# A change to a kernel

A Trainium2 kernel in raw Bass. Each change is traced through the code before it is run; then its result is given, and at the end why.

## The inputs

From the reference program:

~~~python
D_MODEL = 1024
BATCH = 1
SEQ = 512
DEPTH = 1
GDN_HEADS = 8
GDN_HEAD_DIM = 128
GDN_WIDTH = GDN_HEADS * GDN_HEAD_DIM
CONV_WIDTH = 4
GDN_CHUNK = 64
FOX_HEADS = 16
FOX_HEAD_DIM = 64
FOX_WIDTH = FOX_HEADS * FOX_HEAD_DIM
FOX_BLOCK = 128
D_FF = -(-8 * D_MODEL // (3 * 256)) * 256
EPS = 1e-6
IN_SPLITS = (
    GDN_WIDTH, GDN_WIDTH, GDN_WIDTH,
    GDN_WIDTH,
    GDN_HEADS, GDN_HEADS,
    FOX_WIDTH, FOX_WIDTH, FOX_WIDTH,
    FOX_HEADS,
    FOX_WIDTH,
    D_MODEL, D_MODEL,
)
D_IN = sum(IN_SPLITS)
kernel_name = "hybrid_gdn_fox_gated_merge"
_drawn_inputs = setup_inputs
def setup_inputs(seed: int = 0) -> dict:
    key = jax.random.key(seed)
    ks = jax.random.split(key, 20)
    f32 = jnp.float32
    def dense(k, fan_in, fan_out):
        return jax.random.normal(k, (DEPTH, fan_in, fan_out), f32) * fan_in ** -0.5
    def gain(k, n):
        return 1.0 + 0.02 * jax.random.normal(k, (DEPTH, n), f32)
    x = jax.random.normal(ks[0], (BATCH, SEQ, D_MODEL), f32)
    dt = jnp.exp(jax.random.uniform(ks[5], (DEPTH, GDN_HEADS), f32,
                                    minval=np.log(1e-3), maxval=np.log(1e-1)))
    return {
        "x": x,
        "norm_mix_w": gain(ks[1], D_MODEL),
        "w_in": dense(ks[2], D_MODEL, D_IN),
        "conv_w": jax.random.normal(ks[3], (DEPTH, CONV_WIDTH, 3 * GDN_WIDTH), f32) * CONV_WIDTH ** -0.5,
        "a_log": jnp.log(jax.random.uniform(ks[4], (DEPTH, GDN_HEADS), f32, minval=1.0, maxval=16.0)),
        "dt_bias": dt + jnp.log(-jnp.expm1(-dt)),
        "gdn_norm_w": gain(ks[6], GDN_HEAD_DIM),
        "fox_f_bias": jax.random.uniform(ks[7], (DEPTH, FOX_HEADS), f32, minval=1.0, maxval=4.0),
        "w_branch_a": dense(ks[8], GDN_WIDTH, D_MODEL),
        "w_branch_b": dense(ks[9], FOX_WIDTH, D_MODEL),
        "w_out": dense(ks[10], D_MODEL, D_MODEL),
        "norm_ffn_w": gain(ks[11], D_MODEL),
        "w_gate": dense(ks[12], D_MODEL, D_FF),
        "w_up": dense(ks[13], D_MODEL, D_FF),
        "w_down": dense(ks[14], D_FF, D_MODEL),
        "norm_final_w": 1.0 + 0.02 * jax.random.normal(ks[15], (D_MODEL,), f32),
    }
def setup_inputs(seed=0):
    import zlib
    import numpy as np
    out = dict(_drawn_inputs(seed))
    spreads = {}
    factors = {'norm_mix_w': 4.354, 'gdn_norm_w': 8.0, 'norm_ffn_w': 13.378, 'norm_final_w': 8.189}
    for name, (base, spread) in spreads.items():
        noise = np.random.default_rng([zlib.crc32(name.encode()), seed]).standard_normal(out[name].shape)
        drawn = base * np.exp(spread * noise) if base else spread * noise
        out[name] = __import__('jax').numpy.asarray(drawn.astype(out[name].dtype))
    for name, factor in factors.items():
        out[name] = (out[name] * factor).astype(out[name].dtype)
    return out
~~~

## The kernel

This version passes the check below. Parts that the changes do not touch are left out, as marked.

~~~python
from contextlib import ExitStack
import concourse.bass as bass
from concourse import mybir
ALU = mybir.AluOpType
ACT = mybir.ActivationFunctionType
F32 = mybir.dt.float32
F32R = mybir.dt.float32r
BF16 = mybir.dt.bfloat16
P = 128
EPS = 1e-6
NEG = -1e30
def hybrid_block(nc, x, norm_mix_w, w_in, conv_w, a_log, dt_bias, gdn_norm_w, fox_f_bias, w_branch_a,
                 w_branch_b, w_out, norm_ffn_w, w_gate, w_up, w_down, norm_final_w, out):
    _, T, D = x.shape
    DK = gdn_norm_w.shape[1]
    H = a_log.shape[1]
    FH = fox_f_bias.shape[1]
    FD = D // FH
    TAPS = conv_w.shape[1]
    F = w_gate.shape[2]
    C = P
    TT, KT, FT = T // P, D // P, F // P
    NCONV = 3 * H
    assert (T, KT, DK, H, FH, FD, TAPS) == (512, 8, P, 8, 16, 64, 4) and FT % 2 == 0
    W = H * DK
    GZ, GA = 3 * W, 4 * W
    FQ = GA + 2 * H
    FK, FV, FF = FQ + D, FQ + 2 * D, FQ + 3 * D
    FO = FF + FH
    MA, MB = FO + D, FO + 2 * D
    UNIT = KT * P
# ... lines 32 to 38 left out
    NMIX, NFFN, GNW = TAPS * NCONV, TAPS * NCONV + KT, TAPS * NCONV + 2 * KT
    NPRM = GNW + 1
    cum_dram = nc.dram_tensor("cum_dram", [FH, T], F32).ap()
    gate_dram = nc.dram_tensor("gate_dram", [3, KT, P, T], F32).ap()
    GATES = (GZ, MA, MB)
    FILL = 6
    with ExitStack() as ctx:
        def sem(name):
            return ctx.enter_context(nc.semaphore(name))
        def keep(name, shape, dt=F32):
            return ctx.enter_context(nc.sbuf_tensor(name, shape, dt))
        h_hi = keep("h_hi", [P, KT, T], F32R)
        h_lo = keep("h_lo", [P, KT, T], F32R)
        raw = keep("raw", [P, 4, UNIT])
# ... lines 53 to 57 left out
        after = keep("after", [P, P])
# ... lines 59 to 61 left out
        ident_b = keep("ident_b", [P, P], BF16)
        mask_b = keep("mask_b", [P, P], BF16)
        half_neg = keep("half_neg", [P, 2 * H])
        prm = keep("prm", [P, NPRM])
        gate = keep("gate", [P, 2, T])
        tmp = keep("tmp", [P, 2, T])
        ss = keep("ss", [P, TT])
        ms = keep("ms", [P, TT])
        rstd = keep("rstd", [P, TT])
        with ExitStack() as part:
            def sb(name, shape, dt=F32):
                return part.enter_context(nc.sbuf_tensor(name, shape, dt))
            x_nat = sb("x_nat", [P, TT, D])
            xn = sb("xn", [P, TT, D])
# ... lines 76 to 79 left out
        with ExitStack() as part:
            def sb(name, shape, dt=F32):
                return part.enter_context(nc.sbuf_tensor(name, shape, dt))
# ... lines 83 to 89 left out
            E = sb("E", [P, H, C])
            L = sb("L", [P, H, C])
# ... lines 92 to 97 left out
            S = sb("S", [P, H, DK])
# ... lines 99 to 108 left out
            cum = sb("cum", [FH, T])
# ... lines 110 to 123 left out
        with ExitStack() as part:
            def sb(name, shape, dt=F32):
                return part.enter_context(nc.sbuf_tensor(name, shape, dt))
# ... lines 127 to 132 left out
            NS = TT * (TT + 1) // 2 * P
# ... lines 134 to 146 left out
        with ExitStack() as part:
            def sb(name, shape, dt=F32):
                return part.enter_context(nc.sbuf_tensor(name, shape, dt))
            y_hi = sb("y_hi", [P, KT, T], F32R)
            y_lo = sb("y_lo", [P, KT, T], F32R)
            gin = sb("gin", [P, 2, 2, T])
        with ExitStack() as part:
            def sb(name, shape, dt=F32):
                return part.enter_context(nc.sbuf_tensor(name, shape, dt))
            with ExitStack() as inner:
                xn2 = inner.enter_context(nc.sbuf_tensor("xn2", [P, TT, D], F32))
# ... lines 158 to 160 left out
        x_res = mixT[:, :, :].rearrange("p (t a) n -> p t (a n)", t=TT)
        back = tmp
        ps = ctx.enter_context(nc.psum_tensor("ps", [P, 8, 512], F32))
        x_loaded = [sem(f"x_loaded{t}") for t in range(TT)]
# ... lines 165 to 169 left out
        unit_done = sem("unit_done")
        consts_ready = sem("consts_ready")
        prm_turned = sem("prm_turned")
        prm_ready = sem("prm_ready")
        sq_summed = sem("sq_summed")
        ms_ready = sem("ms_ready")
        rstd_ready = sem("rstd_ready")
        x_scaled = sem("x_scaled")
        x_turned = sem("x_turned")
        h_high = sem("h_high")
        h_low = sem("h_low")
        wsm_zero = sem("wsm_zero")
        wsm_high = sem("wsm_high")
# ... lines 183 to 186 left out
        gate_sums = sem("gate_sums")
        gexp_ready = sem("gexp_ready")
        cum_taken = sem("cum_taken")
        cum_stored = sem("cum_stored")
        conv_seed = sem("conv_seed")
        conv_tap = sem("conv_tap")
# ... lines 193 to 282 left out
        out_added = sem("out_added")
# ... lines 284 to 288 left out
        down_taken = sem("down_taken")
        down_turned = sem("down_turned")
        down_added = sem("down_added")
        fin_ready = sem("fin_ready")
        stored = sem("stored")
        LEAD = {conv_bank: 4, fill_taken: 2, gate_stored[0]: 16, gate_stored[1]: 16, ab_mul: 4, out_taken: 4,
# ... lines 295 to 299 left out
        def led(s, n):
            return n + LEAD[s]
        block = ctx.enter_context(nc.Block())
        def heads(t):
            return t.unsqueeze(2).broadcast_to([P, t.shape[1], C])
        def half(t, q):
            return t[:, 4 * q:4 * q + 4, :]
        def banks(b, n=1):
            return ps[:, b:b + n, :]
        def half_bank(b):
            return ps[:, b, 0:256].rearrange("p (h c) -> p h c", h=4)
        def odd(t, n):
            if len(t.shape) == 3:
                return t.rearrange("p h (r two s) -> p h r two s", two=2, s=2 << n)[:, :, :, 1, :]
            return t.rearrange("p (r two s) -> p r two s", two=2, s=2 << n)[:, :, 1, :]
        def odd_like(t, n):
            return t.rearrange("p (r s) -> p r s", s=2 << n)
        def bank4(b):
            return ps[:, b, :].rearrange("p (h c) -> p h c", h=4)
        TASKS = [(h, b) for h in range(2) for b in range(TT)]
        START = [h * NS + b * (b + 1) // 2 * P for h, b in TASKS]
        @block.sync
        def _(sp):
# ... lines 323 to 329 left out
            def col_tile(wt, col):
                return wt[0].rearrange("(k p) n -> p k n", p=P)[:, :, bass.ds(col, P)]
            def load(q, r, src, first=False):
                if not first:
                    sp.wait_ge(w_low, 4 * q + r - 3)
                sp.dma_start(raw[:, r, :].rearrange("p (k n) -> p k n", n=src.shape[2]), src)\
                    .then_inc(w_loaded[r], 16)
# ... lines 337 to 384 left out
            for t in range(TT):
                sp.wait_ge(fin_ready, t + 1)
                sp.dma_start(y_tiles[:, t, :], x_res[:, t, :]).then_inc(stored, 16)
            sp.wait_ge(stored, 16 * TT)
        @block.gpsimd
        def _(pool):
# ... lines 391 to 400 left out
            pool.wait_ge(consts_ready, 9)
            def select(t, pattern, base, cm, op, fill):
                return pool.affine_select(out=t, in_=t, compare_op=op, fill=fill, base=base, pattern=pattern,
                                          channel_multiplier=cm)
# ... lines 405 to 412 left out
            for n in range(5):
# ... lines 414 to 417 left out
                select(v, [[2 * s, P // (2 * s)], [0, s]], s - 1, -1, ALU.is_ge, 0.0).then_inc(consts_ready, 1)
            def power(dst, src, n):
                return pool.tensor_tensor(dst, src, half_neg[:, 0:n], ALU.pow)
            def low_part(q, r):
                pool.wait_ge(w_high, 4 * q + r + 1)
                pool.tensor_tensor(w_lo[:, r % 2, :], raw[:, r, :], w_hi[:, r % 2, :], ALU.subtract)\
                    .then_inc(w_low, 1)
            def units(first, n):
                with pool.Fori(0, n) as i:
                    for r in range(4):
                        low_part(i + first, r)
            def row_norms(n):
                for t in range(TT):
                    pool.wait_ge(ms_ready, TT * n + t + 1)
                    power(rstd[:, t:t + 1], ms[:, t:t + 1], 1).then_inc(rstd_ready, 1)
            row_norms(0)
            units(QKV0, NCONV // 4)
            low_part(GATE0, 0)
            low_part(GATE0, 1)
            with pool.Fori(0, TT // 2) as i:
                for c2 in range(2):
                    c = i * 2 + c2
                    def ahead(u):
                        n = c2 * FILL + u + 2
                        low_part(i * 3 + (GATE0 + n // 4), n % 4)
# ... lines 443 to 448 left out
                    pool.wait_ge(E_masked, c + 1)
                    pool.wait_ge(row_step, c * 3 + 2)
                    pool.tensor_tensor(Eb[:, :, :], E[:, :, :], heads(bn2[:, :]), ALU.mult).then_inc(Eb_ready, 1)
                    ahead(1)
                    ahead(2)
                    ahead(3)
                    ahead(4)
                    pool.wait_ge(osc_step, c * 4 + 3)
                    power(osc[:, :], oss[:, :], H).then_inc(osc_pow, 1)
                    ahead(5)
            low_part(FOX0, 2)
            low_part(FOX0, 3)
            units(FOX0 + 1, FFN0 - FOX0 - 1)
            row_norms(1)
            units(FFN0, DOWN0 + FT // 4 - FFN0)
            for r in range(2):
# ... lines 465 to 467 left out
        def _(act):
            def high_part(q, r, first=False):
                act.wait_ge(w_loaded[r], 16 * q + 16)
                if not first:
                    act.wait_ge(unit_done, 4 * q + r - 1)
                act.activation(w_hi[:, r % 2, :], raw[:, r, :], ACT.Copy).then_inc(w_high, 1)
            def high_ahead(q, r):
                high_part(q if r < 2 else q + 1, (r + 2) % 4)
            def squares(src, dst, loaded=None):
                for t in range(TT):
                    if loaded:
                        act.wait_ge(loaded[t], 16)
                    act.activation(dst[:, t, :], src[:, t, :], ACT.Square,
                                   accum_out=ss[:, t:t + 1]).then_inc(sq_summed, 1)
            def norm_high(n, col):
                for k in range(KT):
                    act.wait_ge(x_turned, KT * n + k + 1)
                    act.activation(h_hi[:, k, :], ps[:, k % 4, :], ACT.Copy,
                                   scale=prm[:, col + k:col + k + 1]).then_inc(h_high, 1)
            squares(x_nat, xn, x_loaded)
            act.wait_ge(prm_turned, 1)
            act.activation(prm[:, :], ps[:, 7, 0:NPRM], ACT.Copy).then_inc(prm_ready, 1)
            high_part(0, 0, True)
            high_part(0, 1, True)
            act.wait_ge(prm_ready, 1)
            norm_high(0, NMIX)
            def conv(q, r, first=False):
                high_ahead(q, r)
                act.wait_ge(unit_done, 4 * q + r + 1)
                if not (first and r < 2):
                    act.wait_ge(conv_out, 4 * q + r - 1)
                act.activation(cv[:, r % 2, :], ps[:, r, :], ACT.Copy,
                               scale=prm[:, bass.ds(4 * q + (3 * NCONV + r), 1)]).then_inc(conv_seed, 1)
                act.wait_ge(conv_tap, 12 * q + 3 * r + 3)
                act.activation(qkv[:, bass.ds(4 * q + r, 1), :], cv[:, r % 2:r % 2 + 1, :], ACT.Silu)\
                    .then_inc(conv_out, 1)
            for r in range(4):
                conv(0, r, True)
            act.wait_ge(small_unit, 1)
            act.activation(smT, ps[0:32, 4, :], ACT.Copy).then_inc(small_copied, 1)
            for r in range(4):
                conv(1, r)
# ... lines 510 to 512 left out
                    act.wait_ge(gate_exp, 1)
                    act.activation(gabs[:, :, :], gabs[:, :, :], ACT.Exp, scale=-1.0).then_inc(gate_exp, 1)
                    act.activation(gb[:, :, :], gb[:, :, :], ACT.Exp, scale=-1.0).then_inc(gate_exp, 1)
                    act.activation(alog[:, :], alog[:, :], ACT.Exp).then_inc(gate_exp, 1)
                    act.wait_ge(gate_exp, 2)
                    act.activation(gabs[:, :, :], gabs[:, :, :], ACT.Ln, bias=1.0).then_inc(gate_exp, 1)
            with act.Fori(2, NCONV // 4) as i:
                for r in range(4):
                    conv(i, r)
            act.wait_ge(gate_sums, 2)
            act.activation(gexp[:, :, :], ps[:, 5, 0:3 * TT * H].rearrange("p (a n) -> p a n", a=3),
                           ACT.Exp).then_inc(gexp_ready, 1)
            act.activation(cum[:, :], ps[0:FH, 6, :], ACT.Copy).then_inc(cum_taken, 1)
            act.wait_ge(cum_taken, 1)
            act.dma_start(cum_dram, cum[:, :]).then_inc(cum_stored, 16)
            act.wait_ge(conv_out, NCONV)
            def chunk(i, c2):
                c = i * 2 + c2
                cols = bass.ds(c * C, C)
                def fill_done(u):
                    n = c2 * FILL + u
                    q, r = i * 3 + (GATE0 + n // 4), n % 4
                    high_ahead(q, r)
                    act.wait_ge(unit_done, 4 * q + r + 1)
                    s = gate_stored[u % 2]
                    act.wait_ge(s, led(s, c * (16 * FILL // 2) + 16 * (u // 2)))
                    act.activation(gate[:, u % 2, :], ps[:, 6 + u % 2, :], ACT.Copy if u >= 2 else ACT.Silu)\
                        .then_inc(fill_taken, 1)
                    act.wait_ge(fill_taken, led(fill_taken, c * FILL + u + 1))
                    act.dma_start(gate_dram[u // 2, bass.ds(c * 2 + u % 2, 1)].rearrange("a p n -> p (a n)"),
                                  gate[:, u % 2, :]).then_inc(s, 16)
                act.wait_ge(of_turned, led(of_turned, c * 2))
                act.activation(kS[:, :, :], qkv[:, H:2 * H, cols], ACT.Copy).then_inc(staged, 1)
                act.activation(qS[:, :, :], qkv[:, 0:H, cols], ACT.Copy).then_inc(staged, 1)
                for h in range(H):
                    act.wait_ge(k_turned, c * 2 + h // 4 + 1)
                    act.activation(junk[:, h, :], bank4(2 + h // 4)[:, h % 4, :], ACT.Square,
                                   accum_out=ksum[:, H + h:H + h + 1]).then_inc(squared, 1)
                for h in range(H):
                    act.wait_ge(q_turned, c * 2 + h // 4 + 1)
                    act.activation(of[:, h, :], bank4(h // 4)[:, h % 4, :], ACT.Square,
                                   accum_out=ksum[:, h:h + 1]).then_inc(squared, 1)
                fill_done(0)
                act.wait_ge(D_done, c * 2 + 2)
# ... lines 557 to 559 left out
                for a in range(2):
                    act.wait_ge(Z_turned, c * 2 + a + 1)
                    act.activation(half(Zm, a), bank4(4 + a), ACT.Copy).then_inc(Z_ready, 1)
                for a in range(2):
                    act.wait_ge(qk_turned, c * 2 + a + 1)
                    act.activation(half(qkT, a), bank4(a), ACT.Copy).then_inc(qkT_ready, 1)
                fill_done(2)
                for n in range(5):
                    for a in range(2):
                        act.wait_ge(T_turned, c * 10 + 2 * n + a + 1)
                        act.activation(half(Tm, a), bank4(4 + a), ACT.Copy).then_inc(T_ready, 1)
                for a in range(2):
                    act.wait_ge(Y_done, c * 12 + 10 + a + 1)
                    act.activation(half(Yn, a)[0:64], half_bank(2 + a)[0:64], ACT.Copy, scale=-1.0)\
                        .then_inc(Y_ready, 1)
                for a in range(2):
                    act.wait_ge(Zd_done, c * 12 + 10 + a + 1)
                    act.activation(half(Zm, a)[0:64, :, 64:P], half_bank(4 + a)[0:64], ACT.Copy)\
                        .then_inc(Z_ready, 1)
                fill_done(3)
                for h in range(H):
                    act.wait_ge(qs_done, c * 2 + h // 4 + 1)
                    act.activation(o[:, h, :], bank4(4 + h // 4)[:, h % 4, :], ACT.Copy,
                                   scale=gexp[:, 0, bass.ds(c * H + h, 1)]).then_inc(qs_ready, 1)
                for a in range(2):
                    act.wait_ge(w_done, led(w_done, c * 2 + a + 1))
                    act.activation(half(w, a), bank4(2 + a), ACT.Copy).then_inc(w_ready, 1)
                for h in range(H):
                    act.wait_ge(o_ready, led(o_ready, c * 2 + h // 4 + 1))
                    act.activation(of[:, h, :], o[:, h, :], ACT.Square,
                                   accum_out=oss[:, h:h + 1]).then_inc(o_squared, 1)
                fill_done(4)
                fill_done(5)
                for a in range(2):
                    act.wait_ge(of_turned, led(of_turned, c * 2 + a + 1))
                    act.activation(mixT[:, 4 * a:4 * a + 4, cols], bank4(2 + a), ACT.Copy).then_inc(oT_ready, 1)
            with act.Fori(0, TT // 2) as i:
                chunk(i, 0)
                chunk(i, 1)
            def fox(i, products, attention):
# ... lines 600 to 605 left out
                if attention:
                    for t, (h, b) in enumerate(TASKS):
                        act.wait_ge(score_taken, 8 * i - 8 + t + 1)
                        s = probs[:, START[t]:START[t] + (b + 1) * P]
                        act.activation(s, s, ACT.Exp, bias=nmax[:, t:t + 1], scale=-1.0,
                                       accum_out=psum_p[:, t:t + 1]).then_inc(probs_ready, 1)
                if products:
                    act.dma_start(cumb[:, :, :], cum_dram[bass.ds(2 * i, 2), :].partition_broadcast(P))\
                        .then_inc(cumb_loaded, 16)
                    high_ahead(q, 0)
                    act.wait_ge(unit_done, 4 * q + 1)
                    act.activation(vT[:, :], ps[:, 0, :], ACT.Copy).then_inc(v_taken, 1)
                    high_ahead(q, 1)
                    act.wait_ge(unit_done, 4 * q + 2)
# ... lines 620 to 624 left out
                    for h in range(2):
                        for v in range(2):
                            act.activation(k2[v * FD:(v + 1) * FD, h, :], ps[h * FD:(h + 1) * FD, 2, :],
                                           ACT.Copy).then_inc(k_taken, 1)
                    high_ahead(q, 3)
                    act.wait_ge(unit_done, 4 * q + 4)
                    if attention:
                        act.wait_ge(b_mul, led(b_mul, i))
                    act.activation(efo, ps[:, 3, :], ACT.Exp, scale=-1.0).then_inc(fo_exp, 1)
            act.wait_ge(cum_stored, 16)
            for s in range(2):
                act.wait_ge(gate_stored[s], led(gate_stored[s], 16 * (3 * KT // 2)))
# ... lines 637 to 640 left out
            def branches(i):
                for r in range(4):
                    high_ahead(i + AB0, r)
                    if r == 1:
                        for j in range(2):
                            act.wait_ge(gin_loaded[j], 16 * i + 16)
                            act.activation(gin[:, j, :, :], gin[:, j, :, :], ACT.Sigmoid).then_inc(ab_gate, 1)
            branches(0)
            act.wait_ge(a_low, led(a_low, KT))
            for t in range(TT):
                act.dma_start(x_res[:, t, :], x[0].rearrange("(t p) d -> p t d", p=P)[:, t, :])\
                    .then_inc(xres_loaded, 16)
            with act.Fori(1, KT // 2) as i:
                branches(i)
            with act.Fori(0, KT // 4) as i:
                for r in range(4):
                    high_ahead(i + OUT0, r)
                    act.wait_ge(unit_done, (i + OUT0) * 4 + r + 1)
                    act.wait_ge(out_turned, led(out_turned, i * 4 + r - 1))
                    act.activation(back[:, r % 2, :], ps[:, r, :], ACT.Copy).then_inc(out_taken, 1)
            act.wait_ge(out_added, led(out_added, KT))
            squares(x_res, xn2)
            norm_high(1, NFFN)
            def ffn(i):
                for r in range(4):
                    high_ahead(i + FFN0, r)
                    if r % 2 == 0:
                        act.wait_ge(unit_done, (i + FFN0) * 4 + r + 1)
                        act.wait_ge(ffn_mul, led(ffn_mul, i * 2 + r // 2 - 1))
                        act.activation(gate[:, r // 2, :], ps[:, r, :], ACT.Silu).then_inc(ffn_gate, 1)
# ... lines 671 to 675 left out
                    high_ahead(i + DOWN0, r)
            for j in range(KT):
                act.wait_ge(unit_done, 4 * (DOWN0 + FT // 4) + j // 4 + 1)
                if j >= 2:
                    act.wait_ge(down_turned, j - 1)
                act.activation(back[:, j % 2, :], ps[:, j, :], ACT.Copy).then_inc(down_taken, 1)
            act.wait_ge(down_added, KT)
            squares(x_res, raw)
        @block.vector
        def _(dve):
            def copy(dst, src):
                return dve.tensor_copy(dst, src)
            def split(hi, lo, src, high, low_, n):
                copy(hi, src).then_inc(high, 1)
                dve.wait_ge(high, n + 1)
                dve.tensor_tensor(lo, src, hi.bitcast(F32), ALU.subtract).then_inc(low_, 1)
            def rms(n, scale):
                for t in range(TT + 1):
                    if t < TT:
                        dve.wait_ge(sq_summed, TT * n + t + 1)
                        dve.tensor_scalar(ms[:, t:t + 1], ss[:, t:t + 1], 1.0 / D, EPS, ALU.mult, ALU.add)\
                            .then_inc(ms_ready, 1)
                    if t > 0:
                        dve.wait_ge(rstd_ready, TT * n + t)
                        scale(t - 1)
            def norm_low(n, col):
                for k in range(KT):
                    dve.wait_ge(h_high, KT * n + k + 1)
                    dve.scalar_tensor_tensor(out=h_lo[:, k, :], in0=ps[:, k % 4, :],
                                             scalar=prm[:, col + k:col + k + 1],
                                             in1=h_hi[:, k, :].bitcast(F32), op0=ALU.mult,
                                             op1=ALU.subtract).then_inc(h_low, 1)
# ... lines 708 to 716 left out
            def conv(q, r):
                dve.wait_ge(conv_seed, q * 4 + r + 1)
                for n in range(1, TAPS):
                    if n > 1:
                        dve.wait_ge(conv_tap, q * 12 + 3 * r + n - 1)
                    dve.scalar_tensor_tensor(
                        out=cv[:, r % 2, n:T], in0=ps[:, r, 0:T - n],
                        scalar=prm[:, bass.ds(q * 4 + ((TAPS - 1 - n) * NCONV + r), 1)],
                        in1=cv[:, r % 2, n:T], op0=ALU.mult, op1=ALU.add).then_inc(conv_tap, 1)
                dve.wait_ge(conv_tap, q * 12 + 3 * r + 3)
                dve.sem_inc(conv_bank, 1)
            for r in range(4):
                conv(0, r)
            small = ps[:, 5, 0:TT * 32].rearrange("p (t n) -> p t n", t=TT)
            for r in range(4):
# ... lines 732 to 741 left out
                if r == 2:
                    dve.wait_ge(gate_exp, 5)
                    dve.scalar_tensor_tensor(out=sp[:, :, :], in0=gv[:, :, :], scalar=0.0, in1=gabs[:, :, :],
                                             op0=ALU.max, op1=ALU.add).then_inc(gate_step, 1)
                    dve.tensor_scalar(gb[:, :, :], gb[:, :, :], 1.0, None, ALU.add).then_inc(gate_step, 1)
                    dve.wait_ge(gate_step, 2)
                    dve.reciprocal(beta[:, :].rearrange("p (t h) -> p t h", t=TT), gb[:, :, :])\
# ... lines 749 to 757 left out
            dve.wait_ge(state_zero, 1)
            dve.wait_ge(gexp_ready, 1)
            dve.wait_ge(conv_out, NCONV)
            def chunk(i, c2):
                c = i * 2 + c2
                cols = bass.ds(c * C, C)
                hc = bass.ds(c * H, H)
                dve.wait_ge(of_ready, led(of_ready, c))
                copy(vS[:, :, :], qkv[:, 2 * H:3 * H, cols]).then_inc(staged_v, 1)
                for a in range(2):
                    dve.wait_ge(squared, c * 16 + 4 * a + 4)
# ... lines 769 to 952 left out
            for j in range(KT):
                dve.wait_ge(down_turned, j + 1)
                dve.tensor_tensor(x_res[:, :, j * P:(j + 1) * P], x_res[:, :, j * P:(j + 1) * P],
                                  ps[:, j, :].rearrange("p (t n) -> p t n", t=TT), ALU.add)\
                    .then_inc(down_added, 1)
            dve.wait_ge(wfin_loaded, 16)
            rms(2, lambda t: dve.scalar_tensor_tensor(
# ... lines 960 to 962 left out
        def _(pe):
            def turn(dst, src):
                return pe.transpose(dst, src, ident[:src.shape[0], :src.shape[0]])
            def turn_rows(n, src):
                for k in range(KT):
                    if k >= 4:
                        pe.wait_ge(h_low, KT * n + k - 3)
                    for t in range(TT):
                        if k == 0:
                            pe.wait_ge(x_scaled, TT * n + t + 1)
                        last = turn(ps[:, k % 4, t * P:(t + 1) * P], src[:, t, k * P:(k + 1) * P])
                    last.then_inc(x_turned, 1)
            PASSES = [(wl, xl, k) for k in range(KT) for wl, xl in ((0, 0), (0, 1), (1, 0))]
            def product(bank, wts, acts, n):
                wl, xl, k = PASSES[n]
                return pe.matmul(ps[:, bank, :], wts[wl][k], acts[xl][:, k, :], start=(n == 0),
                                 stop=(n == len(PASSES) - 1))
            def slot(r):
                return [[half_w[:, r % 2, k * P:(k + 1) * P] for k in range(KT)] for half_w in (w_hi, w_lo)]
            def unit(q, r, hi, lo, tasks=(), last_input=None):
                pe.wait_ge(w_low, 4 * q + r + 1)
                tasks = list(tasks)
                every = max(1, len(PASSES) // max(1, len(tasks)))
                for n in range(len(PASSES)):
# ... lines 987 to 990 left out
                    last = product(r, slot(r), (hi, lo), n)
                last.then_inc(unit_done, 1)
                for task in tasks:
                    task()
            pe.wait_ge(consts_ready, 26)
            pe.wait_ge(prm_loaded, 64)
            turn(ps[:, 7, 0:NPRM], prm_rows[0:NPRM, :]).then_inc(prm_turned, 1)
            turn_rows(0, xn)
            def conv(q, r, last_input=None):
                pe.wait_ge(conv_bank, q * 4 + r + 1)
                unit(q, r, h_hi, h_lo, (), last_input)
# ... lines 1002 to 1006 left out
            for n in range(len(PASSES)):
                last = product(4, small_w, (h_hi, h_lo), n)
            last.then_inc(small_unit, 1)
            for r in range(4):
                conv(1, r)
                if r == 0:
                    pe.wait_ge(small_copied, 1)
                    for t in range(TT):
                        last = turn(ps[:, 5, t * 32:(t + 1) * 32], smT[:, t * P:(t + 1) * P])
                    last.then_inc(small_back, 1)
            pe.wait_ge(gate_step, 4)
            for n, lhs in enumerate((step[:, 3 * P:4 * P], after[:, :], step[:, 4 * P:5 * P])):
                last = pe.matmul(ps[:, 5, n * TT * H:(n + 1) * TT * H], lhs, g[:, :], start=True, stop=True)
            last.then_inc(gate_sums, 1)
            for t in range(TT):
                last = pe.matmul(ps[0:FH, 6, :], sp[:, t, H:3 * H], step[:, (3 - t) * P:(3 - t) * P + T],
                                 start=(t == 0), stop=(t == TT - 1))
            last.then_inc(gate_sums, 1)
            with pe.Fori(2, NCONV // 4) as i:
                for r in range(4):
                    conv(i, r)
            pe.wait_ge(conv_tap, 3 * NCONV)
            pe.wait_ge(gexp_ready, 1)
            pe.wait_ge(cum_taken, 1)
            def chunk(i, c2):
                c = i * 2 + c2
                at = [0]
                def fill(m):
                    for _ in range(m):
                        u, n = divmod(at[0], len(PASSES))
                        nn = c2 * FILL + u
                        q, r = i * 3 + (GATE0 + nn // 4), nn % 4
                        if n == 0:
                            pe.wait_ge(w_low, 4 * q + r + 1)
                            pe.wait_ge(fill_taken, led(fill_taken, c * FILL + u - 1))
                        last = product(6 + u % 2, slot(r), (h_hi, h_lo), n)
                        if n == len(PASSES) - 1:
                            last.then_inc(unit_done, 1)
                        at[0] += 1
                def per_head(a, do, sem_):
                    for h in range(4):
                        last = do(h, 4 * a + h)
                    last.then_inc(sem_, 1)
                def mm(dst, lhs, rhs):
                    return pe.matmul(dst, lhs, rhs, start=True, stop=True)
                fill(8)
                pe.wait_ge(staged, c * 2 + 1)
                pe.wait_ge(oT_ready, led(oT_ready, c * 2))
                for a in range(2):
                    per_head(a, lambda h, n: turn(bank4(2 + a)[:, h, :], kS[:, n, :]), k_turned)
                pe.wait_ge(staged, c * 2 + 2)
                pe.wait_ge(o_ready, led(o_ready, c * 2))
                for a in range(2):
                    per_head(a, lambda h, n: turn(bank4(a)[:, h, :], qS[:, n, :]), q_turned)
                fill(16)
                pe.wait_ge(staged_v, c + 1)
                pe.wait_ge(S_ready, led(S_ready, c * 8))
                for a in range(2):
                    per_head(a, lambda h, n: turn(bank4(4 + a)[:, h, :], vS[:, n, :]), v_turned)
                fill(8)
                pe.wait_ge(squared, c * 16 + 16)
                pe.wait_ge(gm_ready, c + 1)
                for a in range(2):
                    mm(ps[:, a, :], step[:, 3 * P:4 * P], half(gm, a).rearrange("p h c -> p (h c)"))\
                        .then_inc(D_done, 1)
                fill(16)
                pe.wait_ge(E_exp, c + 1)
                for a in range(2):
                    per_head(a, lambda h, n: mm(bank4(a)[:, h, :], kS[:, n, :], kS[:, n, :]), G_done)
                fill(8)
                pe.wait_ge(Kd_ready, c * 2 + 2)
                for a in range(2):
                    per_head(a, lambda h, n: mm(bank4(2 + a)[:, h, :], qS[:, n, :], kS[:, n, :]), qk_done)
                fill(12)
                for a in range(2):
                    pe.wait_ge(T_step, c * 4 + 2 * a + 2)
                    pe.wait_ge(Vb_ready, c * 2 + a + 1)
                    per_head(a, lambda h, n: turn(bank4(4 + a)[:, h, :], Tm[:, n, :]), Z_turned)
                for a in range(2):
                    pe.wait_ge(qk_ready, c * 2 + a + 1)
# ... lines 1087 to 1140 left out
            def fox(i, products, attention):
# ... lines 1142 to 1163 left out
                    def go():
                        pe.wait_ge(probs_ready, 8 * a + t + 1)
                        if t == 0:
                            pe.wait_ge(score_taken, 8 * a + 8)
                        if t >= 3:
                            pe.wait_ge(probsT_ready, led(probsT_ready, 8 * a + t - 2))
                        for k in range(b + 1):
                            s = START[t] + k * P
                            last = turn(ps[:, 4 + t % 3, k * P:(k + 1) * P], probs[:, s:s + P])
                        last.then_inc(probs_turned, 1)
# ... lines 1174 to 1176 left out
                    def go():
                        pe.wait_ge(probsT_ready, led(probsT_ready, 8 * a + t + 1))
                        if t == 0:
                            pe.wait_ge(b_mul, led(b_mul, a))
                        for k in range(b + 1):
                            s = START[t] + k * P
                            last = pe.matmul(ps[:, 7, t * FD:(t + 1) * FD], probsT[:, s:s + P],
                                             v_nat[:, k, h * FD:(h + 1) * FD], start=(k == 0), stop=(k == b))
                        if t == 7:
                            last.then_inc(pv_done, 1)
                    return go
                def o_turn():
                    pe.wait_ge(o_taken, led(o_taken, 2 * a + 2))
                    for b in range(TT):
                        last = turn(ps[:, 7, b * P:(b + 1) * P], o_nat[:, b, :])
                    last.then_inc(o_turned, 1)
                def v_turn():
                    pe.wait_ge(v_taken, i + 1)
                    for b in range(TT):
                        last = turn(ps[:, 5, b * P:(b + 1) * P], vT[:, b * P:(b + 1) * P])
                    last.then_inc(v_back, 1)
                if products:
                    q = i + FOX0
# ... lines 1200 to 1223 left out
            fox(FH // 2, False, True)
            pe.wait_ge(b_low, led(b_low, FH // 2 - 1))
            for r in range(2, 4):
                unit(AB0, r, b_hi, b_lo, (), None if r > 2 else (b_low, led(b_low, FH // 2)))
# ... lines 1228 to 1231 left out
            def out_group(i):
                def back_turn(r):
                    def go():
                        pe.wait_ge(out_taken, led(out_taken, i * 4 + r + 1))
                        pe.wait_ge(out_added, led(out_added, i * 4 + r - 1))
                        for t in range(TT):
                            last = turn(ps[:, 4 + r % 2, t * P:(t + 1) * P], back[:, r % 2, t * P:(t + 1) * P])
                        last.then_inc(out_turned, 1)
                    return go
                for r in range(4):
# ... lines 1242 to 1250 left out
            turn_rows(1, xn2)
            def ffn(i, last_input=None):
                for r in range(4):
                    s = ffn_mul if r % 2 else ffn_gate
                    pe.wait_ge(s, led(s, i * 2 + r // 2 - 1))
                    unit(i + FFN0, r, h_hi, h_lo, (), None if r else last_input)
            pe.wait_ge(h_low, 2 * KT - 1)
            ffn(0, (h_low, 2 * KT))
            with pe.Fori(1, FT // 2) as i:
                ffn(i)
            def down(q, r, k, first=False, final=False):
                pe.wait_ge(w_low, 4 * q + r + 1)
                n = 0
                for wt, xt in ((w_hi, f_hi), (w_hi, f_lo), (w_lo, f_hi)):
                    for kk in range(2):
                        for j in range(4):
                            s = kk * 512 + j * P
                            last = pe.matmul(ps[:, r % 2 * 4 + j, :], wt[:, r % 2, s:s + P],
                                             xt[:, bass.ds(k + kk, 1), :], start=(first and n < 4),
                                             stop=(final and n >= 20))
                            n += 1
                last.then_inc(unit_done, 1)
            pe.wait_ge(ffn_mul, led(ffn_mul, FT))
            pe.wait_ge(ffn_low, led(ffn_low, FT - 1))
            for r in range(4):
                down(DOWN0, r, r // 2 * 2, first=(r < 2))
            pe.wait_ge(ffn_low, led(ffn_low, FT))
            with pe.Fori(1, FT // 4) as i:
                for r in range(4):
                    down(i + DOWN0, r, i * 4 + r // 2 * 2)
            for r in range(2):
                down(DOWN0 + FT // 4, r, FT - 2, final=True)
            for j in range(KT):
                pe.wait_ge(down_taken, j + 1)
                for t in range(TT):
                    last = turn(ps[:, j, t * P:(t + 1) * P], back[:, j % 2, t * P:(t + 1) * P])
                last.then_inc(down_turned, 1)
_INS = ["x", "norm_mix_w", "w_in", "conv_w", "a_log", "dt_bias", "gdn_norm_w", "fox_f_bias", "w_branch_a",
        "w_branch_b", "w_out", "norm_ffn_w", "w_gate", "w_up", "w_down", "norm_final_w"]
def kernel(**inputs):
    import numpy as _np
    import concourse.bacc as _bacc
    from concourse import mybir as _mybir
    from concourse.bass_utils import run_bass_kernel_spmd as _run
    nc = _bacc.Bacc("TRN2", target_bir_lowering=False, num_devices=1)
    arrays, args = {}, []
    for name in _INS:
        a = _np.ascontiguousarray(inputs[name])
        arrays[f"in_{name}"] = a
        args.append(nc.dram_tensor(f"in_{name}", a.shape, _mybir.dt.from_np(a.dtype), kind="ExternalInput").ap())
    shape = arrays["in_x"].shape
    args.append(nc.dram_tensor("out_0", shape, _mybir.dt.float32, kind="ExternalOutput").ap())
    hybrid_block(nc, *args)
    r = _run(nc, [arrays], core_ids=[0])
    return r.results[0]["out_0"]
~~~

## The check

Each version is built for the chip and then run in the instruction-level simulator with its race detector on. The run must end, and the outputs must be finite and agree with the reference within bounds. A version can fail by a data race, a semaphore race, a deadlock, NaN or inf, wrong values, a read of memory that it has not written, or a refusal by the build. The simulator fills memory that was never written with NaN and refuses most reads of bytes that still belong to an earlier tile.

## Change 1, to the kernel above

~~~diff
--- before.py
+++ after.py
@@ -65,7 +65,8 @@
         prm = keep("prm", [P, NPRM])
         gate = keep("gate", [P, 2, T])
         tmp = keep("tmp", [P, 2, T])
-        ss = keep("ss", [P, TT])
+        ss = keep("ss", [P, 2 * TT])
+        ms_half = keep("ms_half", [P, TT])
         ms = keep("ms", [P, TT])
         rstd = keep("rstd", [P, TT])
         with ExitStack() as part:
@@ -173,6 +174,7 @@
         prm_ready = sem("prm_ready")
         sq_summed = sem("sq_summed")
         ms_ready = sem("ms_ready")
+        ms_halved = sem("ms_halved")
         rstd_ready = sem("rstd_ready")
         x_scaled = sem("x_scaled")
         x_turned = sem("x_turned")
@@ -452,9 +454,9 @@
                     ahead(1)
                     ahead(2)
                     ahead(3)
-                    ahead(4)
                     pool.wait_ge(osc_step, c * 4 + 3)
                     power(osc[:, :], oss[:, :], H).then_inc(osc_pow, 1)
+                    ahead(4)
                     ahead(5)
             low_part(FOX0, 2)
             low_part(FOX0, 3)
@@ -473,18 +475,20 @@
                 act.activation(w_hi[:, r % 2, :], raw[:, r, :], ACT.Copy).then_inc(w_high, 1)
             def high_ahead(q, r):
                 high_part(q if r < 2 else q + 1, (r + 2) % 4)
-            def squares(src, dst, loaded=None):
+            def half_squares(a, src, dst):
+                cols = slice(a * D // 2, (a + 1) * D // 2)
                 for t in range(TT):
-                    if loaded:
-                        act.wait_ge(loaded[t], 16)
-                    act.activation(dst[:, t, :], src[:, t, :], ACT.Square,
-                                   accum_out=ss[:, t:t + 1]).then_inc(sq_summed, 1)
+                    act.activation(dst[:, t, cols], src[:, t, cols], ACT.Square,
+                                   accum_out=ss[:, a * TT + t:a * TT + t + 1]).then_inc(sq_summed, 1)
             def norm_high(n, col):
                 for k in range(KT):
                     act.wait_ge(x_turned, KT * n + k + 1)
                     act.activation(h_hi[:, k, :], ps[:, k % 4, :], ACT.Copy,
                                    scale=prm[:, col + k:col + k + 1]).then_inc(h_high, 1)
-            squares(x_nat, xn, x_loaded)
+            for t in range(TT):
+                act.wait_ge(x_loaded[t], 16)
+                act.activation(xn[:, t, :], x_nat[:, t, :], ACT.Square,
+                               accum_out=ss[:, t:t + 1]).then_inc(sq_summed, 1)
             act.wait_ge(prm_turned, 1)
             act.activation(prm[:, :], ps[:, 7, 0:NPRM], ACT.Copy).then_inc(prm_ready, 1)
             high_part(0, 0, True)
@@ -516,15 +520,16 @@
                     act.activation(alog[:, :], alog[:, :], ACT.Exp).then_inc(gate_exp, 1)
                     act.wait_ge(gate_exp, 2)
                     act.activation(gabs[:, :, :], gabs[:, :, :], ACT.Ln, bias=1.0).then_inc(gate_exp, 1)
+            act.wait_ge(gate_sums, 2)
+            act.activation(cum[:, :], ps[0:FH, 6, :], ACT.Copy).then_inc(cum_taken, 1)
+            act.wait_ge(cum_taken, 1)
+            act.dma_start(cum_dram, cum[:, :]).then_inc(cum_stored, 16)
             with act.Fori(2, NCONV // 4) as i:
                 for r in range(4):
                     conv(i, r)
             act.wait_ge(gate_sums, 2)
             act.activation(gexp[:, :, :], ps[:, 5, 0:3 * TT * H].rearrange("p (a n) -> p a n", a=3),
                            ACT.Exp).then_inc(gexp_ready, 1)
-            act.activation(cum[:, :], ps[0:FH, 6, :], ACT.Copy).then_inc(cum_taken, 1)
-            act.wait_ge(cum_taken, 1)
-            act.dma_start(cum_dram, cum[:, :]).then_inc(cum_stored, 16)
             act.wait_ge(conv_out, NCONV)
             def chunk(i, c2):
                 c = i * 2 + c2
@@ -563,11 +568,12 @@
                 for a in range(2):
                     act.wait_ge(qk_turned, c * 2 + a + 1)
                     act.activation(half(qkT, a), bank4(a), ACT.Copy).then_inc(qkT_ready, 1)
-                fill_done(2)
                 for n in range(5):
                     for a in range(2):
                         act.wait_ge(T_turned, c * 10 + 2 * n + a + 1)
                         act.activation(half(Tm, a), bank4(4 + a), ACT.Copy).then_inc(T_ready, 1)
+                    if n == 2:
+                        fill_done(2)
                 for a in range(2):
                     act.wait_ge(Y_done, c * 12 + 10 + a + 1)
                     act.activation(half(Yn, a)[0:64], half_bank(2 + a)[0:64], ACT.Copy, scale=-1.0)\
@@ -576,7 +582,6 @@
                     act.wait_ge(Zd_done, c * 12 + 10 + a + 1)
                     act.activation(half(Zm, a)[0:64, :, 64:P], half_bank(4 + a)[0:64], ACT.Copy)\
                         .then_inc(Z_ready, 1)
-                fill_done(3)
                 for h in range(H):
                     act.wait_ge(qs_done, c * 2 + h // 4 + 1)
                     act.activation(o[:, h, :], bank4(4 + h // 4)[:, h % 4, :], ACT.Copy,
@@ -584,6 +589,7 @@
                 for a in range(2):
                     act.wait_ge(w_done, led(w_done, c * 2 + a + 1))
                     act.activation(half(w, a), bank4(2 + a), ACT.Copy).then_inc(w_ready, 1)
+                fill_done(3)
                 for h in range(H):
                     act.wait_ge(o_ready, led(o_ready, c * 2 + h // 4 + 1))
                     act.activation(of[:, h, :], o[:, h, :], ACT.Square,
@@ -652,14 +658,17 @@
                     .then_inc(xres_loaded, 16)
             with act.Fori(1, KT // 2) as i:
                 branches(i)
-            with act.Fori(0, KT // 4) as i:
+            for i in range(KT // 4):
                 for r in range(4):
                     high_ahead(i + OUT0, r)
                     act.wait_ge(unit_done, (i + OUT0) * 4 + r + 1)
                     act.wait_ge(out_turned, led(out_turned, i * 4 + r - 1))
                     act.activation(back[:, r % 2, :], ps[:, r, :], ACT.Copy).then_inc(out_taken, 1)
+                    if (i, r) == (1, 1):
+                        act.wait_ge(out_added, led(out_added, 4))
+                        half_squares(0, x_res, xn2)
             act.wait_ge(out_added, led(out_added, KT))
-            squares(x_res, xn2)
+            half_squares(1, x_res, xn2)
             norm_high(1, NFFN)
             def ffn(i):
                 for r in range(4):
@@ -679,8 +688,11 @@
                 if j >= 2:
                     act.wait_ge(down_turned, j - 1)
                 act.activation(back[:, j % 2, :], ps[:, j, :], ACT.Copy).then_inc(down_taken, 1)
+                if j == 3:
+                    act.wait_ge(down_added, 4)
+                    half_squares(0, x_res, raw)
             act.wait_ge(down_added, KT)
-            squares(x_res, raw)
+            half_squares(1, x_res, raw)
         @block.vector
         def _(dve):
             def copy(dst, src):
@@ -690,11 +702,21 @@
                 dve.wait_ge(high, n + 1)
                 dve.tensor_tensor(lo, src, hi.bitcast(F32), ALU.subtract).then_inc(low_, 1)
             def rms(n, scale):
+                if n > 0:
+                    dve.wait_ge(sq_summed, (2 * n) * TT)
+                    dve.tensor_scalar(ms_half[:, :], ss[:, 0:TT], 1.0 / D, EPS, ALU.mult, ALU.add)\
+                        .then_inc(ms_halved, 1)
+                    dve.wait_ge(ms_halved, n)
                 for t in range(TT + 1):
-                    if t < TT:
-                        dve.wait_ge(sq_summed, TT * n + t + 1)
+                    if t < TT and n == 0:
+                        dve.wait_ge(sq_summed, t + 1)
                         dve.tensor_scalar(ms[:, t:t + 1], ss[:, t:t + 1], 1.0 / D, EPS, ALU.mult, ALU.add)\
                             .then_inc(ms_ready, 1)
+                    elif t < TT:
+                        dve.wait_ge(sq_summed, 2 * n * TT + t + 1)
+                        dve.scalar_tensor_tensor(out=ms[:, t:t + 1], in0=ss[:, TT + t:TT + t + 1],
+                                                 scalar=1.0 / D, in1=ms_half[:, t:t + 1], op0=ALU.mult,
+                                                 op1=ALU.add).then_inc(ms_ready, 1)
                     if t > 0:
                         dve.wait_ge(rstd_ready, TT * n + t)
                         scale(t - 1)
@@ -1025,8 +1047,6 @@
             with pe.Fori(2, NCONV // 4) as i:
                 for r in range(4):
                     conv(i, r)
-            pe.wait_ge(conv_tap, 3 * NCONV)
-            pe.wait_ge(gexp_ready, 1)
             pe.wait_ge(cum_taken, 1)
             def chunk(i, c2):
                 c = i * 2 + c2
@@ -1049,7 +1069,9 @@
                     last.then_inc(sem_, 1)
                 def mm(dst, lhs, rhs):
                     return pe.matmul(dst, lhs, rhs, start=True, stop=True)
-                fill(8)
+                fill(12)
+                pe.wait_ge(conv_tap, 3 * NCONV)
+                pe.wait_ge(gexp_ready, 1)
                 pe.wait_ge(staged, c * 2 + 1)
                 pe.wait_ge(oT_ready, led(oT_ready, c * 2))
                 for a in range(2):
@@ -1058,7 +1080,7 @@
                 pe.wait_ge(o_ready, led(o_ready, c * 2))
                 for a in range(2):
                     per_head(a, lambda h, n: turn(bank4(a)[:, h, :], qS[:, n, :]), q_turned)
-                fill(16)
+                fill(8)
                 pe.wait_ge(staged_v, c + 1)
                 pe.wait_ge(S_ready, led(S_ready, c * 8))
                 for a in range(2):
@@ -1069,7 +1091,7 @@
                 for a in range(2):
                     mm(ps[:, a, :], step[:, 3 * P:4 * P], half(gm, a).rearrange("p h c -> p (h c)"))\
                         .then_inc(D_done, 1)
-                fill(16)
+                fill(12)
                 pe.wait_ge(E_exp, c + 1)
                 for a in range(2):
                     per_head(a, lambda h, n: mm(bank4(a)[:, h, :], kS[:, n, :], kS[:, n, :]), G_done)
@@ -1077,7 +1099,7 @@
                 pe.wait_ge(Kd_ready, c * 2 + 2)
                 for a in range(2):
                     per_head(a, lambda h, n: mm(bank4(2 + a)[:, h, :], qS[:, n, :], kS[:, n, :]), qk_done)
-                fill(12)
+                fill(8)
                 for a in range(2):
                     pe.wait_ge(T_step, c * 4 + 2 * a + 2)
                     pe.wait_ge(Vb_ready, c * 2 + a + 1)
@@ -1258,6 +1280,11 @@
             ffn(0, (h_low, 2 * KT))
             with pe.Fori(1, FT // 2) as i:
                 ffn(i)
+            def down_turn(j):
+                pe.wait_ge(down_taken, j + 1)
+                for t in range(TT):
+                    last = turn(ps[:, j, t * P:(t + 1) * P], back[:, j % 2, t * P:(t + 1) * P])
+                last.then_inc(down_turned, 1)
             def down(q, r, k, first=False, final=False):
                 pe.wait_ge(w_low, 4 * q + r + 1)
                 n = 0
@@ -1269,6 +1296,8 @@
                                              xt[:, bass.ds(k + kk, 1), :], start=(first and n < 4),
                                              stop=(final and n >= 20))
                             n += 1
+                            if final and r == 1 and n % 5 == 2 and n > 5:
+                                down_turn(n // 5 - 1)
                 last.then_inc(unit_done, 1)
             pe.wait_ge(ffn_mul, led(ffn_mul, FT))
             pe.wait_ge(ffn_low, led(ffn_low, FT - 1))
@@ -1280,11 +1309,8 @@
                     down(i + DOWN0, r, i * 4 + r // 2 * 2)
             for r in range(2):
                 down(DOWN0 + FT // 4, r, FT - 2, final=True)
-            for j in range(KT):
-                pe.wait_ge(down_taken, j + 1)
-                for t in range(TT):
-                    last = turn(ps[:, j, t * P:(t + 1) * P], back[:, j % 2, t * P:(t + 1) * P])
-                last.then_inc(down_turned, 1)
+            for j in range(KT // 2, KT):
+                down_turn(j)
 _INS = ["x", "norm_mix_w", "w_in", "conv_w", "a_log", "dt_bias", "gdn_norm_w", "fox_f_bias", "w_branch_a",
         "w_branch_b", "w_out", "norm_ffn_w", "w_gate", "w_up", "w_down", "norm_final_w"]
 def kernel(**inputs):
~~~

### Trace

1. The hunks in order.
 - Buffers: `ss` grows to [P, 2*TT] and `ms_half` [P, TT] is new.
 - Semaphore `ms_halved` is new.
 - Pool: `ahead(4)` moves behind the `osc` power.
 - ACT: `half_squares(a, src, dst)` squares half the columns. The first norm keeps full rows.
 - ACT: the `cum` copy from bank 6 and its DMA move ahead of the conv loop.
 - ACT chunk: `fill_done(2)` goes into the T loop after n == 2, and `fill_done(3)` goes after `w_ready`.
 - ACT: the OUT loop is unrolled, with `half_squares(0, x_res, xn2)` at (1, 1). `half_squares(0, x_res, raw)` is placed at j == 3 of the tail.
 - DVE: `rms` combines two halves.
 - PE: two waits move into `chunk`, and the fills change from 8,16,8,16,8,12 to 12,8,8,12,8,8.
 - PE: four `down_turn` calls go into the last down unit.

2. Does the count of `sq_summed` fit? The first norm adds 4. For n = 1, half 0 brings it to 8 and half 1 to 12; for n = 2 the values are 16 and 20. DVE waits `(2 * n) * TT` = 8 and 16, then `2 * n * TT + t + 1` = 9..12 and 17..20. `ms_halved` reaches 1 and 2, matching `dve.wait_ge(ms_halved, n)`. `ms_ready` still rises by 4 per norm. The value is ss0/D + EPS + ss1/D, which is right, and its operands are SBUF fp32. Rewriting `ss[:, 0:TT]` follows `out_added` or `down_added`, which DVE increments after its earlier reads. This closes.

3. Is the earlier `cum` copy ordered? PE issues both `gate_sums` increments after `pe.wait_ge(gate_step, 4)` and before its conv loop from 2. ACT has finished conv(1, 3) by then and owes PE nothing for those sums. PE still waits `cum_taken` before `fill` writes bank 6. `cum` may lie on the first part's bytes, but PE's reads of `xn` precede `gate_sums` on its queue, and DVE's scaling precedes PE through `x_scaled`. This closes.

4. Is a moved PE wait missing? `fill(12)` writes bank 6 only (bank 7 from pass 24). The conv banks 0 to 3 and the `gexp` bank 5 are first written by the turns, after `pe.wait_ge(conv_tap, 3 * NCONV)` and `pe.wait_ge(gexp_ready, 1)`. This closes for these banks.

5. Do the fills still meet their consumers? Printed totals are now 12, 20, 28, 40, 48, 56, formerly 68 at the end. Unit 0 ends at pass 24, inside the third fill, before the `squared` wait, so `fill_done(0)` can run. Unit 1 ends at 48, after `E_exp` and G. Where `fill_done(1)` stands (ACT lines 557 to 559) and the later fills (lines 1087 to 1140) are left out, so whether 144 passes are reached cannot be settled here. The pool's `ahead(4)` prepares the next chunk's unit 0, and `osc_pow` now comes before it, which adds no new dependency to the norm.

6. The tail of the down projection. `n % 5 == 2 and n > 5` holds at n = 7, 12, 17, 22, giving `down_turn` 0..3. They write banks 0..3, while r = 1 accumulates in banks 4..7. ACT's copies of j = 0..3 wait only for the r = 0 `unit_done`, so `down_taken` arrives during r = 1. At j == 3 ACT waits `down_added` 4, which needs the turn at n = 22; PE gives it without needing j = 4. `raw` is overwritten next. Its last pool read, `low_part` for r = 1, precedes PE's `w_low` wait, then the turns, then `down_added`. No cycle and no overlap is seen here.

7. Is `xn2` free when the early `half_squares(0, x_res, xn2)` writes it? Parts are nested stacks that close before the next opens, so successive parts reuse one base. The fourth part's first tensor is `y_hi` [P, KT, T], 8 x 512 x 4 = 16384 bytes per partition. The fifth part's first tensor is `xn2` [P, TT, D], 4 x 1024 x 4 = 16384 bytes. Between them only `y_lo` and `gin` are taken, both later in the fourth part. So `xn2` lies on `y_hi`. The early half writes `xn2[:, t, 0:512]`, bytes 4096t to 4096t + 2047, which are `y_hi[:, 2t, :]`, K tiles 0, 2, 4 and 6.

8. When is `y_hi` last read? The unit calls in `out_group` are left out, but the OUT units carry the product of `w_out` with the merged branches, and `y_hi`/`y_lo` are the only tensors of that part in a unit's hi/lo shape. A unit runs `product` over all eight k, with `acts[xl][:, k, :]`. There are KT = 8 OUT units, `(i, r)` from (0, 0) to (1, 3).

9. What does ACT know at (1, 1)? It has waited `unit_done` for `(i + OUT0) * 4 + r + 1`, that is units 0..5 of OUT, and `led(out_added, 4)`, which covers the transposes of results 0..3. Neither shows that units 6 and 7 have read their operands. Their weights are already allowed: `high_ahead` at (1, 0) and (1, 1) made those high parts. So PE may run units 6 and 7 while ACT overwrites `y_hi`. The old code waited `led(out_added, KT)` before any square, which needs the transposed result 7 and hence every unit; that wait now guards half 1 only. The Trainium skill's architecture page states that engines run in parallel and synchronize only through semaphores, so no queue order helps.

10. Could a hidden wait order them? Unit 7's result is copied to `back` by ACT after the early squares, at (1, 3). `out_taken` for (1, 2) and (1, 3) also comes after. A PE wait tied to those would only delay what PE issues behind it. For safety ACT would have to wait on PE's unit 7, and no printed ACT line before the squares does.

11. Weighing. The riskiest open point besides this is the hidden fill distribution. The overlap in steps 7 to 9 follows from printed allocations and waits: ACT writes bytes that PE still reads in the last two OUT units. Wrong values could follow, but the race detector should meet the unordered accesses first. The forecast is a data race on `y_hi`/`xn2`.

Verdict before the run: it fails with a data race (chance of passing: 6 in 100).

### Result

The version failed with a data race.

~~~text
RaceCondition: Single-core race (core 0)
WRITE(xn2) without proper synchronization with prior op READ(y_hi) which is PE instruction #4083, but this WRITE is only synchronized with PE instructions through #4080.
Prior Instruction I-5907 :  PE Matmult out=[dt.float32@ps_set+1024:[[4096, 128], [1, 512]]] in=[dt.float32r@y_hi_set:[[4096, 128], [1, 512]], dt.float32r@w_lo_set:[[2048, 128], [1, 128]]] start_tensor_calc=False stop_tensor_calc=False tile_size=(128, 128) tile_position=(0, 0) 
Current Instruction I-1964 : ACT Activation wait:S[out_added]>=6 out=[dt.float32@xn2_set:[[4096, 128], [1, 512]], dt.float32@ss_set:[[8, 128], [1, 1]]] in=[dt.float32@mixT_set:[[4096, 128], [1, 512]], 0, 1, 0] func=ActivationFunctionType.Square  update:S[sq_summed]++1
~~~

## Trying a fix

Step 9 found it: the WRITE is `half_squares(0, x_res, xn2)` under `S[out_added]>=6`; the READ is #4083, third pass of unit (1, 2) into bank 2, beyond #4080. The write must follow the final OUT `unit_done`, already awaited at (1, 3).

~~~diff
--- before.py
+++ after.py
@@ -665,5 +665,5 @@
                     act.wait_ge(out_turned, led(out_turned, i * 4 + r - 1))
                     act.activation(back[:, r % 2, :], ps[:, r, :], ACT.Copy).then_inc(out_taken, 1)
-                    if (i, r) == (1, 1):
+                    if (i, r) == (1, 3):
                         act.wait_ge(out_added, led(out_added, 4))
                         half_squares(0, x_res, xn2)
~~~

At (1, 3) ACT has waited for the eighth OUT `unit_done`, so all PE reads of `y_hi` precede the squares. Result 3 needs nothing from ACT after that copy, so `out_added` adds no cycle, and `sq_summed` keeps its counts. PE got past `chunk`, which likely clears the hidden fills. The down tail, with its `raw` writes and interleaved turns, has yet to run; its printed waits close, so a pass is likely. Chance of passing: 88 in 100.

The patched version passed the check.

The pass confirms that awaiting the last OUT unit orders the early squares behind the reads of `y_hi`; the patched version was not run on a chip. It cures the fault. It gives up the overlap of half 0 with units 6 and 7, while half 0 still precedes the wait for all of `out_added`. That the OUT units read `y_hi` rests on left-out lines and the message. No other printed place needs the same change.

## Why change 1 failed

The deciding rule, from the Trainium skill's architecture page, is that engines are ordered only through semaphores. Before the change, `act.wait_ge(out_added, led(out_added, KT))` stood before every square of the second norm and so protected the bytes that `xn2` shares with `y_hi`. On a chip the squares could replace operands that PE has yet to read, giving wrong sums (not run).

The trace in hindsight. The forecast was right. Step 9 decided it, on the overlap from step 7. One numbered step is false in a detail: step 6 says that ACT's copies of j = 0..3 wait only for the r = 0 `unit_done`, but for j = 2 and 3 ACT also runs `act.wait_ge(down_turned, j - 1)`. The turns at n = 7 and n = 12 satisfy those waits, so the conclusion of step 6 stands.

Step 8 inferred that the OUT units read `y_hi`, their call being in left-out lines; the message shows exactly that read. Step 10 asked about a hidden wait; the message shows none that covers the read.

Step 5 left the fill distribution open because of left-out lines. The patched version keeps those fills and passed, which settles that for this check only. The same holds for the `sq_summed` counts of step 2 and the `down_turn` calls of step 6. The trace named no second fault, and the run of the patched version showed none.

To carry over. When work is moved earlier, check its outputs, a throwaway buffer included, as well as its inputs. If an output shares bytes with an earlier scoped tensor, the write must still be ordered after every earlier access of those bytes, on whatever engine.
